# A change to a kernel

A Trainium2 kernel in raw Bass. Each change is traced through the code before it is run; then its result is given, and at the end why.

## The inputs

From the reference program:

~~~python
D_MODEL = 1024
BATCH = 1
SEQ = 256
DEPTH = 2
GRID_W = 64
N_MEM = 256
EPS = 1e-6
POOL_WIDTH = D_MODEL // 2
POOL_GROUPS = 4
POOL_GROUP_W = POOL_WIDTH // POOL_GROUPS
POOL_WINDOWS = (2, 4, 8, 16)
MLA_HEADS = 8
MLA_NOPE = 64
MLA_ROPE = 32
MLA_V = 64
MLA_QK = MLA_NOPE + MLA_ROPE
Q_LORA = D_MODEL // 4
KV_LORA = D_MODEL // 8
ROPE_THETA = 10000.0
Q_BLOCK = 128
W_IN_EVEN = POOL_WIDTH + Q_LORA + KV_LORA + MLA_ROPE
MIX_EVEN = POOL_WIDTH + MLA_HEADS * MLA_V
NA_HEADS = 16
NA_HEAD_DIM = 64
NA_KH = 8
NA_KW = 16
NA_WIDTH = NA_HEADS * NA_HEAD_DIM
MEM_HEADS = 4
MEM_HEAD_DIM = D_MODEL // MEM_HEADS
D_FF = 4 * D_MODEL
N_A = DEPTH // 2
N_B = DEPTH - N_A
D_FF_2 = 2816
D_RNN = 1280
N_GATE_BLOCKS = 5
GATE_BW = D_RNN // N_GATE_BLOCKS
CONV_WIDTH = 4
LRU_C = 8.0
N_HEADS = 16
HEAD_DIM = D_MODEL // N_HEADS
DILATION_PAIRS = ((128, 1), (512, 4), (2048, 16))
N_GROUPS = len(DILATION_PAIRS)
DEEPNORM_ALPHA = float((2 * DEPTH) ** 0.25)
LN_EPS = 1e-5
NEG_INF = -1e30
def setup_inputs(seed=0):
    out = dict(first_inputs(seed))
    for name, value in second_inputs(seed + 1).items():
        if name != "x":
            out[name + "_2"] = value
    return out
def setup_inputs(seed=0):
    import zlib
    import numpy as np
    out = dict(_drawn_inputs(seed))
    spreads = {}
    factors = {'mix_norm_g': 3.968,
     'xattn_norm_g': 8.0,
     'mem_q_g': 8.0,
     'mem_tok_norm_g': 8.0,
     'mem_k_g': 8.0,
     'pool_scale': 4.604,
     'q_lora_g': 8.0,
     'kv_lora_g': 8.0,
     'mla_q_g': 8.0,
     'mla_k_g': 8.0,
     'na_q_g': 8.0,
     'na_k_g': 8.0,
     'na_rpb': 5.233,
     'rg_conv_b_2': 5.529,
     'rg_gate_b_2': 45.699}
    for name, (base, spread) in spreads.items():
        noise = np.random.default_rng([zlib.crc32(name.encode()), seed]).standard_normal(out[name].shape)
        drawn = base * np.exp(spread * noise) if base else spread * noise
        out[name] = __import__('jax').numpy.asarray(drawn.astype(out[name].dtype))
    for name, factor in factors.items():
        out[name] = (out[name] * factor).astype(out[name].dtype)
    return out
~~~

## The kernel

This version passes the check below. Parts that the changes do not touch are left out, as marked.

~~~python
from contextlib import ExitStack
import numpy as np
import concourse.bass as bass
from concourse import mybir
F32 = mybir.dt.float32
F32R = mybir.dt.float32r
ALU = mybir.AluOpType
ACT = mybir.ActivationFunctionType
AX = mybir.AxisListType
P = 128
S = 256
D = 1024
DC = D // P
# ... lines 14 to 20 left out
POOL_WINDOWS = (2, 4, 8, 16)
EPS, LN_EPS = 1e-6, 1e-5
FC = 2816 // P
RC = 1280 // P
DILATIONS = (1, 4, 16)
REACH = 128
HEADS = 16
# ... lines 28 to 34 stand in the diff
SLOT = 11 * P
TRI = 3 * P
NA_COLS = 32 + NA_KW // 2
NA_KEYS = GRID_H * NA_COLS
NA_FROM = (0, GRID_W - NA_COLS)
STREAM = [("mem_k", 8, 1024, 8), ("mem_v", 8, 1024, 4), ("in_t", 4, 1024, 4), ("in_pool", 4, 1024, 2),
          ("uq", 2, 768, 4), ("ukv", 1, 1024, 4), ("out_e", 8, 1024, 8)]
# ... lines 42 to 73 left out
INPUTS = RMS + ["b2", "ln0", "ln1", "ln2", "ln3", "ln4"]
IN0 = {name: DC * n for n, name in enumerate(INPUTS)}
# ... lines 76 to 90 left out
PCOL = starts(PARAMS := [
    ("mix0", 8), ("mix1", 8), ("xa0", 8), ("xa1", 8), ("ff0", 8), ("ff1", 8), ("mt", 8), ("mq0", 2),
    ("mq1", 2), ("mk", 2), ("cq", 2), ("ckv", 1), ("ps", 4), ("mlaq", 1), ("mlak", 1), ("naq", 1),
    ("nak", 1), ("lng", 48), ("lnb", 48), ("cw", 40), ("cb", 10), ("gb", 20), ("lam", 10), ("poolw", 512)])
# ... lines 95 to 99 left out
    def __init__(self, base, i=0, per=0):
        self.base, self.i, self.per = base, i, per
# ... lines 102 to 111 left out
def turns(eng, n, size, first=0, last=0):
    assert n % size == 0
    g = n // size
    first, last = min(first, g), min(last, max(g - first, 0))
    mid = g - first - last
# ... lines 117 to 124 left out
    for k in range(g - last, g):
        yield k * size, 0
def build(nc, dram, out):
    ctx = ExitStack()
    with ctx:
        def sb(name, shape, dt=F32):
            return ctx.enter_context(nc.sbuf_tensor(name, shape, dt))
        def sem(name):
            return ctx.enter_context(nc.semaphore(name))
# ... lines 134 to 140 left out
        in_hi, in_lo = in_both[:, :, 0, :], in_both[:, :, 1, :]
# ... lines 142 to 144 left out
        scr = sb("scr", [P, 2304])
        par = sb("par", [P, NPARAM])
        con = sb("con", [P, NCONST])
        tiny = sb("tiny", [P, 126])
        pt = ctx.enter_context(nc.psum_tensor("pt", [P, 8, 512], F32))
# ... lines 150 to 163 left out
        rcol = tiny[:, 80:82]
# ... lines 165 to 170 left out
        kr_tok, kr_square, kr_cos, kr_sin = (raw[:, n, D:D + 64].rearrange("p (t d) -> p t d", t=2) for n in range(4))
        kr_sum = tiny[:, 14:16]
        eps_qk = tiny[:, 83:84]
# ... lines 174 to 186 left out
        dil_sums = [scr[:, 0:3 * TRI].rearrange("p (g k) -> p g k", g=3),
                    scr[:, 3 * TRI:6 * TRI].rearrange("p (g k) -> p g k", g=3), raw[:, 0:3, D:D + TRI]]
        dil_nmax = [tiny[:, 60 + 2 * n:62 + 2 * n] for n in range(4)]
        dil_esum = [tiny[:, 30 + 2 * n:32 + 2 * n] for n in range(8)]
        k_steps = tiny[:, 82:83]
# ... lines 192 to 195 left out
        na_sums = [raw[:, n, D:D + 2 * NA_KEYS] for n in range(RING)]
        na_nmax = [tiny[:, 60 + 2 * n:62 + 2 * n] for n in range(4)]
        na_esum = [tiny[:, 68 + 2 * n:70 + 2 * n] for n in range(4)]
        eps, lneps = tiny[:, 0:1], tiny[:, 1:2]
        nmax = [tiny[:, 2:4], tiny[:, 4:6]]
        esum = [tiny[:, 6:8], tiny[:, 8:10]]
        rsum = [tiny[:, 10:12], tiny[:, 12:14]]
        q_rstd = tiny[:, 84:116].rearrange("p (t h) -> p t h", t=2)
        ln_rest, ln_restsq, ln_var, ln_rs = (tiny[:, c:c + 2] for c in (50, 52, 54, 56))
        warm = tiny[:, 16:17]
        ln_shift = scr[:, 512:768]
        ln_rest_wide = scr[:, 0:S]
        half_decay, minus_decay = tiny[:, 20:30], tiny[:, 116:126]
        halfb = tiny[:, 30:50]
        sp_t, sp_s, sp_q = tiny[:, 50:60], tiny[:, 60:70], tiny[:, 70:80]
        def probs(h):
            return chunks(y, 2 * (h % 2), 2)
        def k_tok(t):
            return raw[:, 2 * t:2 * t + 2, D:D + 4 * MLA_QK].rearrange("p u (h d) -> p u h d", h=4)
# ... lines 215 to 240 left out
        def gain(name, k=0, n=1, rows=P):
            return par[0:rows, PCOL[name] + k:PCOL[name] + k + n]
# ... lines 243 to 277 left out
        in_hi_ready = sem("in_hi_ready")
        in_ready = sem("in_ready")
# ... lines 280 to 339 left out
        lnsq_ready = sem("lnsq_ready")
        sq_sum = sem("sq_sum")
        rest_part = sem("rest_part")
        rest_ready = sem("rest_ready")
        rest_cols = sem("rest_cols")
        rest_wide = sem("rest_wide")
# ... lines 346 to 353 stand in the diff
        ln_out = sem("ln_out")
        dve_step = sem("dve_step")
        act_step = sem("act_step")
        pool_step = sem("pool_step")
        stored = sem("stored")
        def rg_bank(i):
# ... lines 360 to 421 left out
        def _(pe):
# ... lines 423 to 430 left out
            def abreast(name, wait_src, kq, wide, last, begin=0, bank0=0, both=None, src=None):
# ... lines 432 to 439 left out
                for j in range(begin, wide):
# ... lines 441 to 445 left out
                    if both is not None:
                        mm = by_low(bank0 + j, w_lo[:, u % RING, w], both, last)
                    else:
                        mm = three(pt[:, bank0 + j, 0:S], w_hi[:, u % RING, w], w_lo[:, u % RING, w],
                                   src[0][:, kq, :], src[1][:, kq, :], kq == 0, last)
                    if last:
                        mm.then_inc(unit_used, 1)
            def first_high(name, source, apart):
# ... lines 454 to 456 left out
                pe.wait_ge(in_hi_ready, IN0[source] + 1)
                for j in wide:
                    pe.wait_ge(lo_split, UNIT0[name] + j + 1)
                    nc.tensor.matmul(pt[:, j, 0:S], w_hi[:, (UNIT0[name] + j) % RING, w], in_hi[:, 0, :],
                                     start=True, stop=False)
                for j in wide:
                    nc.tensor.matmul(pt[:, j, 0:S], w_lo[:, (UNIT0[name] + j) % RING, w], in_hi[:, 0, :],
                                     start=False, stop=False)
                pe.wait_ge(in_ready, IN0[source] + 1)
                for j in wide:
                    nc.tensor.matmul(pt[:, j, at:at + S], w_hi[:, (UNIT0[name] + j) % RING, w], in_lo[:, 0, :],
                                     start=False, stop=False)
            def project(name, kc, src, wait_src=None, after=None, each=None, first_k=0, pending=0,
# ... lines 470 to 495 left out
                for k, i in turns(pe, m_n, size, first=1, last=1):
# ... lines 497 to 530 left out
            def from_in(name):
                return lambda k: (in_ready, IN0[name] + k + 1)
            def from_act(name, count=lambda k: k + 1):
                return lambda k: (act_ready, ACT0[name] + count(k))
            def project_tokens(name, within=None):
                u0, halves = UNIT0[name], CHUNKS[name] // 2
                for n in range(halves):
                    pe.wait_ge(acc_free, ACC0[name] + 2 * n - 2)
                    for q in range(4):
                        u = u0 + 4 * n + q
                        pe.wait_ge(lo_split, u + 1)
                        for kk in range(2):
                            k = 2 * q + kk
                            w = slice(kk * 512, kk * 512 + 512)
                            for t in range(2):
                                ts = slice(t * P, t * P + P)
                                o = pt[:, 2 * n + t, :]
                                nc.tensor.matmul(o, in_hi[:, k, ts], w_hi[:, u % RING, w],
                                                 start=(k == 0), stop=False)
                                nc.tensor.matmul(o, in_lo[:, k, ts], w_hi[:, u % RING, w],
# ... lines 551 to 925 left out
            def into_layer_norm(name, kc, wait_src, n, first_k=0, wide=2, begun=0):
# ... lines 927 to 944 left out
                pe.wait_ge(ln_inverse, n + 1)
                broadcast_columns(4, ln_rs).then_inc(rstd_wide, 1)
# ... lines 947 to 954 left out
            for kq in range(1, DC):
                pe.wait_ge(in_ready, IN0["ln0"] + kq + 1)
# ... lines 957 to 1077 left out
        def _(act):
            links = [0]
            def link(ins):
                links[0] += 1
                ins.then_inc(act_step, 1)
                act.wait_ge(act_step, links[0])
# ... lines 1084 to 1103 left out
            def prepare(name, src):
                for k in range(DC):
                    nc.scalar.activation(in_hi[:, k, :], src[:, k, :], ACT.Copy,
                                         scale=gain(name, k)).then_inc(in_hi_ready, 1)
            def mem_high(n):
                act.wait_ge(mem_landed[n], 16)
                for k in (2 * n, 2 * n + 1):
                    nc.scalar.activation(in_hi[:, k, :], spare[:, k, :], ACT.Copy,
                                         scale=gain("mt", k)).then_inc(in_hi_ready, 1)
# ... lines 1113 to 1121 left out
            def next_input(name):
                def go(m):
                    k = m.base
                    act.wait_ge(acc_free, ACC0[PRODUCER[name]] + k + 1)
                    nc.scalar.activation(in_hi[:, k, :], x[:, k, :], ACT.Copy,
                                         scale=1.0 if name == "b2" else gain(name, k)).then_inc(in_hi_ready, 1)
                return go
            def rms_root(name):
                n = RMS.index(name)
                act.wait_ge(stat_ready, n + 1)
                nc.scalar.activation(root, pt[:, 4, 0:S], ACT.Sqrt, bias=eps, scale=1.0 / D).then_inc(root_ready, 1)
# ... lines 1133 to 1137 left out
            def mem_k_norms(m):
# ... lines 1139 to 1145 left out
                if 1 <= g <= MEM_HEADS:
# ... lines 1147 to 1149 left out
                    nc.scalar.activation(hroot[(g - 1) % 2][:, 0:S], pt[:, 6 + (g - 1) % 2, 0:S], ACT.Sqrt,
                                         bias=eps, scale=1.0 / 256).then_inc(hroot_ready, 1)
# ... lines 1152 to 1155 left out
            def vec_roots(name, width, rows=0):
# ... lines 1157 to 1161 left out
                nc.scalar.activation(q_rstd[:, :, 0:h],
                                     pt[:, 7, 0:2 * HEADS].rearrange("p (t h) -> p t h", t=2)[:, :, 0:h],
                                     ACT.Sqrt, bias=eps, scale=1.0 / width).then_inc(vec_root, 1)
# ... lines 1165 to 1190 left out
            def na_exps(h):
# ... lines 1192 to 1194 left out
                for t in range(2):
                    sums_t = na_sums[h % 4][:, t * NA_KEYS:t * NA_KEYS + NA_KEYS]
                    e = nc.scalar.activation(na_window(h, t), sums_t.rearrange("p (r c) -> p r c", r=GRID_H), ACT.Exp,
                                             bias=na_nmax[h % 4][:, t:t + 1], accum_out=na_esum[h % 4][:, t:t + 1])
# ... lines 1199 to 1266 left out
            act.wait_ge(in_ready, DC)
# ... lines 1268 to 1278 left out
            def latents(m):
                if m.base == 0:
                    act.wait_ge(hsum_ready, n + 1)
                    act.wait_ge(head_normed, n)
                    nc.scalar.activation(hroot[0][:, 0:S], pt[:, 6, 0:S], ACT.Sqrt, bias=eps, scale=1.0 / 256)
                    nc.scalar.activation(hroot[0][:, S:2 * S], pt[:, 6, S:2 * S], ACT.Sqrt, bias=eps,
# ... lines 1285 to 1314 left out
            nc.scalar.activation(q_rstd, q_rstd, ACT.Sqrt, bias=eps_qk).then_inc(qk_root, 1)
            nc.scalar.activation(warm, eps_qk, ACT.Exp)
# ... lines 1317 to 1319 left out
            def mla_query_dims(p):
                act.wait_ge(queries_turned, p + 1)
                nc.scalar.activation(chunks(big, 4 + 2 * p, 2)[0:MLA_QK], pt[0:MLA_QK, p, :], ACT.Copy,
                                     scale=gain("mlaq", rows=MLA_QK)).then_inc(query_dims, 1)
# ... lines 1324 to 1327 left out
            def mla_exps(h):
# ... lines 1329 to 1331 left out
                for t in range(2):
                    e = nc.scalar.activation(mla_probs(h)[:, t * S:t * S + S], pt[:, h % 4, t * S:t * S + S], ACT.Exp,
                                             scale=q_rstd[:, t, h:h + 1], bias=na_nmax[h % 4][:, t:t + 1],
# ... lines 1335 to 1346 left out
            for g in range(4):
                nc.scalar.activation(act_hi[:, g, :], pt[:, 6 + g // 2, (g % 2) * S:(g % 2) * S + S],
                                     ACT.Copy, scale=gain("ps", g)).then_inc(act_hi_ready, 1)
# ... lines 1350 to 1379 left out
            def queries_after(name, norm, gained=False):
                def go(m):
                    root_at(norm)(m)
                    for c in range(3) if m.base == 3 else [m.base - 1] if m.base > 3 else []:
                        act.wait_ge(acc_free, ACC0[name] + c + 1)
                        vec_square("na" if name == "na_q" else name, c, 0)
                        if gained:
                            act.wait_ge(vec_sq, VEC0[name] + c + 1)
                            nc.scalar.activation(big[:, c, :], big[:, c, :], ACT.Copy, scale=gain(name, c % 2)
# ... lines 1389 to 1417 left out
            def first_units(name, before, after, middle):
# ... lines 1419 to 1433 left out
                for k, i in turns(act, n - 4, 4, last=1):
# ... lines 1435 to 1445 left out
            def values_after(m):
# ... lines 1447 to 1450 left out
                if m.base == 4:
                    nc.scalar.activation(warm, eps, ACT.Exp)
# ... lines 1453 to 1462 left out
                                     scale=rcol[:, t:t + 1]).then_inc(acc_free, 1)
            na_attend()
            units("out_o", after=next_input("xa1"))
            memory_attention(1)
            mlp(1)
            def ln_squares(n):
# ... lines 1469 to 1476 stand in the diff
                            square(k)
                    if m.base > FIRST_MEAN:
                        act.wait_ge(acc_free, LN_ACC[n] + m.base + 1)
# ... lines 1480 to 1487 stand in the diff
                    return nc.scalar.activation(out[:, k, :], y[:, k, :], ACT.Identity, bias=gain("lnb", n * DC + k))
                for k in range(DC):
                    act.wait_ge(ln_scaled, DC * n + k + 1)
                    if last:
                        shift(x, k).then_inc(ln_out, 1)
                    else:
                        shift(in_hi, k).then_inc(in_hi_ready, 1)
                    if k == 1:
                        split(Pos(held))
                if not last:
                    for k in range(DC):
                        shift(x, k).then_inc(ln_out, 1)
            def swiglu(l, f, n):
# ... lines 1501 to 1519 left out
                layer_norm(n, UNIT0[f"fo{l}{f}"] + 15 + RING, last=(l, f) == (1, 1))
            swiglu(0, 0, 0)
            act.wait_ge(const_ready, 3)
            def gates(n):
                if n:
                    act.wait_ge(gate_exp, 2 * n)
                for q in range(2):
                    nc.scalar.activation(act_a[q], pt[:, 4 + q, 0:S], ACT.Tanh, scale=0.5,
                                         bias=halfb[:, 2 * n + q:2 * n + q + 1]).then_inc(gate_tanh, 1)
                for q in range(2):
# ... lines 1530 to 1532 left out
                    nc.scalar.activation(act_b[q], pt[:, 6 + q, 0:S], ACT.Tanh, scale=0.5,
                                         bias=halfb[:, RC + c:RC + c + 1]).then_inc(gate_tanh, 1)
            def decays(n):
                act.wait_ge(gate_tanh, 4 * n + 2)
                for q in range(2):
                    c = 2 * n + q
                    nc.scalar.activation(big[:, 20 + c, :], act_a[q], ACT.Tanh, scale=half_decay[:, c:c + 1],
                                         bias=half_decay[:, c:c + 1])
                    nc.scalar.activation(lru_a(n)[:, q * S:q * S + S], act_a[q], ACT.Exp, scale=minus_decay[:, c:c + 1],
                                         bias=minus_decay[:, c:c + 1]).then_inc(gate_exp, 1)
# ... lines 1543 to 1549 left out
            def lru_roots(first, last):
                for p in range(first, last):
                    act.wait_ge(gate_exp, 2 * p + 2)
                    nc.scalar.activation(chunks(big, 20 + 2 * p, 2), chunks(big, 20 + 2 * p, 2), ACT.Sqrt
# ... lines 1554 to 1558 left out
            for n, (kind, i) in enumerate(RG_ORDER):
# ... lines 1560 to 1565 left out
                if kind == "u":
                    nc.scalar.activation(big[:, i, :], pt[:, i % 4, 0:S], ACT.Identity, bias=gain("cb", i),
                                         scale=gain("cw", 3 * RC + i)).then_inc(conv0, 1)
# ... lines 1569 to 1571 left out
                if kind == "u" and i == 2:
                    nc.scalar.activation(warm, eps, ACT.Tanh)
# ... lines 1574 to 1579 left out
                        gelu(k)
                if kind == "y" and i >= 5:
                    lru_hi(i - 5)
            units("rg_out", after=ln_squares(1), hold=True)
            layer_norm(1, UNIT0["rg_out"] + 7 + RING)
            swiglu(0, 1, 2)
# ... lines 1586 to 1592 stand in the diff
            units("dq", before=query_half)
            dil_attend()
            units("do", after=ln_squares(4), hold=True)
            layer_norm(4, UNIT0["do"] + 7 + RING)
            swiglu(1, 1, 5)
        @block_.vector
        def _(dve):
            v = nc.vector
            links = [0]
            def link(ins):
                links[0] += 1
                ins.then_inc(dve_step, 1)
                dve.wait_ge(dve_step, links[0])
            def split(u):
# ... lines 1607 to 1610 left out
                v.tensor_tensor(w_lo[:, u.slot(), w], raw[:, u.slot(), w], w_hi[:, u.slot(), w].bitcast(F32),
                                ALU.subtract).then_inc(lo_split, 1)
            def units(name, upm=1, before=None, after=None, hold=False):
                n, u0 = UNITS[name], UNIT0[name]
                size = 4 * upm if n % 4 == 0 else n
                for k, i in turns(dve, n, size, last=1):
# ... lines 1617 to 1628 left out
            def input_low(name, src):
                def go(m):
                    k = m.base
                    dve.wait_ge(in_hi_ready, IN0[name] + k + 1)
                    hi = in_hi[:, k, :].bitcast(F32)
                    if name != "b2":
                        e = v.scalar_tensor_tensor(out=in_lo[:, k, :], in0=src[:, k, :], scalar=gain(name, k),
                                                   in1=hi, op0=ALU.mult, op1=ALU.subtract)
                    else:
                        e = v.tensor_tensor(in_lo[:, k, :], src[:, k, :], hi, ALU.subtract)
                    e.then_inc(in_ready, 1)
# ... lines 1640 to 1643 left out
            def rms_reciprocal(name):
                n = RMS.index(name)
                dve.wait_ge(root_ready, n + 1)
                v.reciprocal(rstd, root).then_inc(rstd_ready, 1)
# ... lines 1648 to 1655 left out
            def add_to_x(bank0=0):
                def go(m):
                    b = bank0 + m.base % 4
                    if m.base < DC - 1:
                        link(v.tensor_tensor(x[:, m(), :], x[:, m(), :], pt[:, b, S:2 * S], ALU.add))
                    v.tensor_tensor(x[:, m(), :], x[:, m(), :], pt[:, b, 0:S], ALU.add
                                    ).then_inc(acc_free, 1)
                return go
            def columns(name, nth):
                dve.wait_ge(cols_ready, nth)
                link(v.tensor_copy(rcol, pt[:, 5, 0:2 * P].rearrange("p (t c) -> p t c", t=2)[:, :, 0]))
            def vec_reciprocal(name, rows=0):
                dve.wait_ge(vec_root, ONCE[name])
                q = q_rstd[:, :, 0:rows if rows else MEM_HEADS]
                e = v.reciprocal(q, q)
                if rows:
                    e = v.reciprocal(all_rstd[0:rows], all_rstd[0:rows])
# ... lines 1673 to 1679 left out
            def tokens(name, dest, width, scaled=True, after_split=None, by_dve=2, hold=False):
                u0, halves = UNIT0[name], CHUNKS[name] // 2
                for n in range(halves):
# ... lines 1683 to 1690 left out
                    for t in range(2):
                        at = t * width + n * 512
                        if scaled:
# ... lines 1694 to 1698 left out
            def mem_k_norms(q):
                g = q - 1
                if 0 <= g < MEM_HEADS:
                    dve.wait_ge(hroot_ready, g + 1)
                    r = hroot[g % 2][:, 0:S]
                    link(v.reciprocal(r, r))
                    for c in range(2):
                        o = big[:, 24 + 2 * g + c, :]
                        e = v.scalar_tensor_tensor(out=o, in0=o, scalar=gain("mk", c), in1=r,
                                                   op0=ALU.mult, op1=ALU.mult)
                    e.then_inc(head_normed, 1)
            def attend(name, heads, maxes, norms, out_of, first=None):
                h0 = HEAD0[name]
                for s in range(heads + 4):
                    if first:
                        first(s)
                    if 2 <= s < heads + 2:
                        h = s - 2
                        dve.wait_ge(exp_ready, h0 + h + 1)
                        link(v.reciprocal(rsum[h % 2], esum[h % 2]))
# ... lines 1719 to 1722 left out
                    if s >= 4:
# ... lines 1724 to 1726 left out
                        v.tensor_tensor(lo, o, hi.bitcast(F32), ALU.subtract).then_inc(act_ready, 1)
# ... lines 1728 to 1732 left out
            def maxes_plain(h):
                link(v.tensor_reduce(nmax[h % 2], pt[:, h % 4, :].rearrange("p (t k) -> p t k", t=2), AX.X,
                                     ALU.max, negate=True))
                return v.tensor_tensor(nmax[h % 2], nmax[h % 2], q_rstd[:, :, h], ALU.mult)
            def na_maxes(h):
                dve.wait_ge(scores_ready, HEAD0["na"] + h + 1)
                dve.wait_ge(bias_masked, h + 1)
                for t in range(2):
                    ts = slice(t * NA_KEYS, t * NA_KEYS + NA_KEYS)
                    e = v.scalar_tensor_tensor(out=na_sums[h % 4][:, ts], in0=pt[:, NA_BANK[h % 4], t * S:t * S + NA_KEYS],
                                               scalar=q_rstd[:, t, h:h + 1], in1=na_bias[h % 6][:, ts],
                                               op0=ALU.mult, op1=ALU.add)
# ... lines 1745 to 1748 left out
            def na_norms(h):
                dve.wait_ge(exp_ready, HEAD0["na"] + h + 1)
                v.reciprocal(na_esum[h % 4], na_esum[h % 4]).then_inc(na_inverse, 1)
# ... lines 1752 to 1758 left out
            def na_low(p):
                dve.wait_ge(act_hi_ready, ACT0["na"] + p + 1)
                v.tensor_tensor(grid_rows(act_lo[:, p, :]), na_out(p), grid_rows(act_hi[:, p, :]).bitcast(F32),
                                ALU.subtract).then_inc(act_ready, 1)
# ... lines 1763 to 1775 left out
            def dil_maxes(h):
# ... lines 1777 to 1780 left out
                for t, r in ((0, slice(0, P)), (1, slice(P, TRI))):
                    e = v.tensor_tensor_reduce(out=dil_sums[h % 3][:, :, r], in0=pt[:, 3 * (h % 2):3 * (h % 2) + 3, r],
                                               in1=dist[:, :, r], scale=-slope, scalar=-NEG, op0=ALU.add, op1=ALU.min,
                                               accum_out=dil_nmax[h % 4][:, t:t + 1])
                e.then_inc(max_ready, 1)
            def dil_attend():
                for s in range(PAIRS + 4):
# ... lines 1788 to 1791 left out
                    if 2 <= s < PAIRS + 2:
                        for h in (2 * s - 4, 2 * s - 3):
                            dve.wait_ge(exp_ready, HEAD0["dil"] + h + 1)
                            v.reciprocal(dil_esum[h % 8], dil_esum[h % 8]).then_inc(dil_inverse, 1)
# ... lines 1796 to 1809 left out
            v.memset(lneps, LN_EPS).then_inc(const_ready, 1)
# ... lines 1811 to 1892 left out
            def latents(q):
# ... lines 1894 to 1903 left out
                if q == 1:
                    for k in range(3):
                        dve.wait_ge(act_hi_ready, ACT0["lat"] + k + 1)
                        v.tensor_tensor(act_lo[:, 8 + k, :], big[:, 8 + k, :], act_hi[:, 8 + k, :].bitcast(F32),
                                        ALU.subtract).then_inc(act_ready, 1)
# ... lines 1909 to 1945 left out
            link(v.tensor_tensor(q_sin[:, :, :, half:], ends[:, :, :, 0:half], over_heads(rope_sin[0][:, :, half:]), ALU.mult))
            v.tensor_tensor(ends, q_cos, q_sin, ALU.add).then_inc(q_roped, 1)
            dve.wait_ge(qk_root, 1)
            link(v.reciprocal(q_rstd, q_rstd))
# ... lines 1950 to 1960 left out
            def mla_maxes(h):
                dve.wait_ge(scores_ready, HEAD0["mla"] + h + 1)
                link(v.tensor_reduce(na_nmax[h % 4], pt[:, h % 4, :].rearrange("p (t k) -> p t k", t=2), AX.X, ALU.max,
                                     negate=True))
                v.tensor_tensor(na_nmax[h % 4], na_nmax[h % 4], q_rstd[:, :, h], ALU.mult).then_inc(max_ready, 1)
            def mla_norms(h):
                dve.wait_ge(exp_ready, HEAD0["mla"] + h + 1)
                link(v.reciprocal(rsum[h % 2], na_esum[h % 4]))
# ... lines 1969 to 1972 left out
            def mla_low(p):
                dve.wait_ge(act_hi_ready, ACT0["mla"] + p + 1)
                v.tensor_tensor(act_lo[:, 4 + p, :], mla_out(p), act_hi[:, 4 + p, :].bitcast(F32), ALU.subtract
                                ).then_inc(act_ready, 1)
            def pool_low(g):
                dve.wait_ge(act_hi_ready, ACT0["pool"] + 2 + g // 2 * 2)
                v.scalar_tensor_tensor(out=act_lo[:, g, :], in0=pt[:, 6 + g // 2, (g % 2) * S:(g % 2) * S + S],
                                       scalar=gain("ps", g), in1=act_hi[:, g, :].bitcast(F32),
                                       op0=ALU.mult, op1=ALU.subtract).then_inc(act_ready, 1)
# ... lines 1982 to 2018 left out
            def mlp(l):
                for h in range(2):
                    m0 = ACC0[f"ff1_{l}{h}"]
                    h0 = HALF0[f"ff1_{l}{h}"]
                    def relu(m):
                        t = act_c[m.base % 2]
                        dve.wait_ge(half_copied, m.shift(h0)(1))
                        v.tensor_tensor(t, pt[:, m.base % 4, 0:S], t, ALU.add).then_inc(acc_free, 1)
# ... lines 2027 to 2033 left out
                    if h == 0:
# ... lines 2035 to 2043 left out
                        for k, i in turns(dve, UNITS[name] - 4, 4, last=1):
# ... lines 2045 to 2078 left out
            def after_values(q):
                if q == 2:
                    vec_reciprocal("na", HEADS)
                if q == 4:
                    for i in range(4):
                        norm_pair(i, 8, 4 + i, gain("nak"))
# ... lines 2085 to 2094 left out
            def into_y(n):
                def go(m):
# ... lines 2097 to 2100 left out
                    if b <= FIRST_MEAN:
                        e = v.scalar_tensor_tensor(out=y[:, b, :], in0=x[:, b, :], scalar=ALPHA, in1=o,
                                                   op0=ALU.mult, op1=ALU.add)
                    else:
                        e = v.tensor_tensor(y[:, b, :], y[:, b, :], o, ALU.add)
                    if b < DC - 1:
                        link(e)
                        e = v.tensor_tensor(y[:, b, :], y[:, b, :], pt[:, b % 4, S:2 * S], ALU.add)
                    e.then_inc(acc_free, 1)
                    if b == FIRST_MEAN:
                        dve.wait_ge(mean_ready, n + 1)
                        link(v.tensor_scalar(ln_shift, pt[:, 4, 0:S], -1.0 / (FIRST_MEAN * P), None, ALU.mult))
                        dve.wait_ge(acc_free, LN_ACC[n] + b + 1)
                        for k in range(b + 1):
                            v.tensor_tensor(y[:, k, :], y[:, k, :], ln_shift, ALU.add).then_inc(centred, 1)
                        for k in range(b + 1, DC):
                            e = v.scalar_tensor_tensor(out=y[:, k, :], in0=x[:, k, :], scalar=ALPHA, in1=ln_shift,
                                                       op0=ALU.mult, op1=ALU.add)
                        link(e)
                return go
            def into_y_centred(n, sums=False):
                def go(m):
# ... lines 2123 to 2125 left out
                    v.scalar_tensor_tensor(out=y[:, b, :], in0=x[:, b, :], scalar=ALPHA, in1=pt[:, b % 4, 0:S],
                                           op0=ALU.mult, op1=ALU.add).then_inc(acc_free, 1)
                    if sums and 0 < b < FIRST_MEAN:
# ... lines 2129 to 2131 left out
                        v.tensor_tensor(mean_sum, y[:, 0, :] if b == 1 else mean_sum, y[:, b, :], ALU.add
                                        ).then_inc(first_sum, 1)
                    if b == FIRST_MEAN:
                        dve.wait_ge(mean_ready, n + 1)
                        dve.wait_ge(acc_free, LN_ACC[n] + b + 1)
                        for k in range(b + 1):
                            v.tensor_tensor(y[:, k, :], y[:, k, :], pt[:, 4, 0:S], ALU.add).then_inc(centred, 1)
                return go
            def layer_norm(n, held, last=False):
                dve.wait_ge(rest_ready, n + 1)
                v.tensor_scalar(ln_rest, pt[:, 6:8, 0], 1.0 / D, None, ALU.mult).then_inc(rest_cols, 1)
# ... lines 2143 to 2169 stand in the diff
                q0 = [(0, 0), (0, 1), (1, 0), (1, 1)].index((l, f)) * FC
                m0, a0 = ACC0[name], ACT0[name]
                h0 = HALF0[name]
                def halves(m):
                    p = Pos(m.base // 2, m.i, m.per // 2)
                    t = (act_c if m.base % 2 else act_b)[p.base % 2]
                    dve.wait_ge(half_copied, m.shift(h0)(1))
                    v.tensor_tensor(t, pt[:, m.base % 4, 0:S], t, ALU.add).then_inc(acc_free, 1)
                    if m.base % 2 == 1:
                        dve.wait_ge(silu_ready, p.shift(q0)(1))
                        dve.wait_ge(acc_free, m.shift(m0)(1))
                        v.scalar_tensor_tensor(out=t, in0=t, scalar=0.5, in1=act_a[p.base % 2],
                                               op0=ALU.mult, op1=ALU.mult).then_inc(up_ready, 1)
                units(name, before=halves)
                units(f"fo{l}{f}", upm=2, before=into_y(n), hold=True)
                layer_norm(n, UNIT0[f"fo{l}{f}"] + 15 + RING, last=(l, f) == (1, 1))
            v.memset(minus_mean, -1.0 / (FIRST_MEAN * P))
            swiglu(0, 0, 0)
            def conv(k):
                acc, u = pt[:, k % 4, 0:S], big[:, k, :]
                dve.wait_ge(conv0, k + 1)
                for s in (1, 2, 3):
                    e = v.scalar_tensor_tensor(out=u[:, s:S], in0=acc[:, 0:S - s],
                                               scalar=gain("cw", (3 - s) * RC + k), in1=u[:, s:S],
                                               op0=ALU.mult, op1=ALU.add)
                    if s < 3:
                        link(e)
# ... lines 2197 to 2199 left out
            def gated(n):
                for q in range(2):
# ... lines 2202 to 2204 left out
                    v.scalar_tensor_tensor(out=big[:, c, :], in0=act_b[q], scalar=1.0, in1=big[:, c, :],
                                           op0=ALU.add, op1=ALU.mult).then_inc(gated_in, 1)
            def one_plus_a(n):
# ... lines 2208 to 2210 left out
                v.scalar_tensor_tensor(out=t, in0=lru_a(n), scalar=1.0, in1=t, op0=ALU.add, op1=ALU.mult
                                       ).then_inc(gated_wide, 1)
            def scan(p):
# ... lines 2214 to 2220 left out
                link(v.memset(lru_a(p)[:, S:S + 1], 0.0))
                link(v.tensor_tensor_scan(chunks(big, 30 + 2 * p, 2), lru_a(p), chunks(big, 20 + 2 * p, 2), 0.0,
                                          ALU.mult, ALU.add))
# ... lines 2224 to 2228 left out
            def lru_lo(p):
                dve.wait_ge(act_hi_ready, ACT0["lru"] + p + 1)
                v.tensor_tensor(act_lo[:, RC + 2 * p:RC + 2 * p + 2, :], big[:, 2 * p:2 * p + 2, :],
                                act_hi[:, RC + 2 * p:RC + 2 * p + 2, :].bitcast(F32), ALU.subtract).then_inc(act_ready, 1)
# ... lines 2233 to 2258 left out
            tokens("kv_v", chunks(big, 32, 8), 1024, scaled=False)
            swiglu(1, 0, 3)
            def query(m):
                dve.wait_ge(half_copied, m.shift(HALF0["dq"])(1))
                v.tensor_tensor(big[:, m(), :], pt[:, m.base % 4, 0:S], big[:, m(), :], ALU.add).then_inc(acc_free, 1)
# ... lines 2264 to 2270 left out
        def _(pool):
            g_ = nc.gpsimd
            def squares(name, src):
                n = RMS.index(name) - 1
                to = y if n else spare
                for k in range(DC):
                    if n:
                        pool.wait_ge(acc_free, ACC0[PRODUCER[name]] + k + 1)
                    g_.tensor_tensor(to[:, k, :], src[:, k, :], src[:, k, :], ALU.mult
                                     ).then_inc(sq_made if k else sq_ready, 1)
                    if k:
                        pool.wait_ge(sq_made, (DC - 1) * n + k)
                        pool.wait_ge(sq_ready, DC * n + k)
                        g_.tensor_tensor(to[:, 0, :], to[:, 0, :], to[:, k, :], ALU.add).then_inc(sq_ready, 1)
            for k in range(1, DC):
# ... lines 2286 to 2288 left out
                g_.tensor_tensor(y[:, 0, :], y[:, 0, :], y[:, k, :], ALU.add).then_inc(mem_summed, 1)
            pool.wait_ge(more_loaded, 32)
            pool.wait_ge(in_ready, DC)
            squares("mix0", x)
            squares("xa0", x)
            g_.tensor_copy(heads_wide.rearrange("p (h d) -> p h d", h=HEADS),
                           ident[0:HEADS, 0:HEADS].unsqueeze(2).broadcast_to([HEADS, HEADS, 64])
                           ).then_inc(heads_wide_ready, 1)
            def relu_square(l, h):
                name = f"ff1_{l}{h}"
                for k, i in turns(pool, 16, 4):
                    for j in range(4):
                        m = Pos(k + j, i, 4)
                        pool.wait_ge(relu_squared, m.shift(HALF0[name])(1))
                        g_.tensor_tensor(act_lo[:, m(), :], act_b[j % 2], act_hi[:, m(), :].bitcast(F32), ALU.subtract
                                         ).then_inc(act_ready, 1)
            def swiglu_lo(l, f):
                name = f"fi{l}{f}"
                for k, i in turns(pool, FC, 2):
                    for j in range(2):
                        m = Pos(k + j, i, 2)
                        pool.wait_ge(act_hi_ready, m.shift(ACT0[name])(1))
                        g_.tensor_tensor(act_lo[:, m(), :], act_c[j % 2], act_hi[:, m(), :].bitcast(F32),
                                         ALU.subtract).then_inc(act_ready, 1)
# ... lines 2313 to 2316 left out
            def na_norm(h):
                pool.wait_ge(na_inverse, h + 1)
                for t in range(2):
                    pr = na_window(h, t)
                    e = g_.tensor_scalar(pr, pr, na_esum[h % 4][:, t:t + 1], None, ALU.mult)
                e.then_inc(odd_normed, 1)
            pool.wait_ge(mask_landed, 64)
            for h in range(NA_HEADS):
# ... lines 2325 to 2327 left out
                if h == 3:
                    pool.wait_ge(vec_sum, VEC0["na"] + 16)
                    for n in range(4):
                        for t in range(2):
                            v = na_probs(n)[:, t * S:t * S + S].rearrange("p (r c) -> p r c", r=GRID_H)
                            e = g_.memset(v[:, :, NA_COLS:GRID_W] if t == 0 else v[:, :, 0:NA_FROM[1]], 0.0)
# ... lines 2334 to 2337 left out
                for t in range(2):
# ... lines 2339 to 2341 left out
                    e = g_.tensor_tensor(na_bias[h % 6][:, at:at + NA_KEYS].rearrange("p (r c) -> p r c", r=GRID_H),
                                         staged[:, :, c0:c0 + NA_COLS],
                                         mask.unsqueeze(1).broadcast_to([P, GRID_H, NA_COLS]), ALU.add)
# ... lines 2345 to 2351 left out
            def norm_sums(n, first=True):
                for k in range(1, FIRST_MEAN) if first else ():
# ... lines 2354 to 2356 left out
                    g_.tensor_tensor(mean_sum, y[:, 0, :] if k == 1 else mean_sum, y[:, k, :], ALU.add
                                     ).then_inc(first_sum, 1)
                for k in range(1, DC - 1):
# ... lines 2360 to 2362 left out
                    g_.tensor_tensor(spare[:, 0, :], spare[:, 0, :], spare[:, k, :], ALU.add).then_inc(sq_sum, 1)
                    if k in (4, 5):
                        if k == 5:
                            pool.wait_ge(rest_part, 2 * n + 1)
                        else:
                            pool.wait_ge(mean_ready, n + 1)
                        pool.wait_ge(acc_free, LN_ACC[n] + k + 2)
                        g_.tensor_tensor(rest_sum, y[:, 4, :] if k == 4 else rest_sum, y[:, k + 1, :], ALU.add
                                         ).then_inc(rest_part, 1)
                pool.wait_ge(rest_copied, n + 1)
                for k in range(DVE_RECENTRE, DC):
                    g_.tensor_tensor(y[:, k, :], y[:, k, :], ln_rest_wide, ALU.subtract).then_inc(recentred, 1)
            swiglu_lo(0, 0)
            norm_sums(0)
            def conv_lo(k):
                pool.wait_ge(act_hi_ready, ACT0["conv"] + k + 1)
                g_.tensor_tensor(act_lo[:, k, :], big[:, k, :], act_hi[:, k, :].bitcast(F32), ALU.subtract
                                 ).then_inc(act_ready, 1)
            for k in range(RC):
                conv_lo(k)
            for p in (0, 2, 3, 4):
# ... lines 2384 to 2386 left out
                g_.tensor_tensor(st, st, chunks(big, 2 * p, 2), ALU.mult).then_inc(scan_input, 1)
# ... lines 2388 to 2392 left out
            for h in range(HEADS):
# ... lines 2394 to 2397 left out
                g_.tensor_tensor(dil_probs(h), sv[:, 0, :], sv[:, 1, :], ALU.add).then_inc(pool_step, 1)
                pool.wait_ge(pool_step, h + 1)
                g_.tensor_tensor(dil_probs(h), dil_probs(h), sv[:, 2, :], ALU.add).then_inc(group_sum, 1)
# ... lines 2401 to 2464 left out
def pack(i):
    w = {}
    kv = i["w_mem_kv"]
    w["mem_k"], w["mem_v"] = stationary(kv[:, :D]), moving(kv[:, D:])
    e = i["w_in_e"][0]
    rope = np.zeros((D, P), np.float32)
# ... lines 2471 to 2478 left out
    w["na_q"], w["na_k"], w["na_v"] = stationary(qkv[:, :D]), stationary(qkv[:, D:2 * D]), moving(qkv[:, 2 * D:])
    w["out_o"] = stationary(i["w_out_o"][0])
    for l in (0, 1):
# ... lines 2482 to 2485 left out
        for f in (0, 1):
            both = stationary(i["ffn_w_in_2"][l, f]).reshape(2, FC, P, D)
            w[f"fi{l}{f}"] = np.ascontiguousarray(both.transpose(1, 0, 2, 3).reshape(2 * FC, P, D))
# ... lines 2489 to 2494 left out
    w["kv_k"], w["kv_v"] = stationary(i["kv_w_2"][:, :D]), moving(i["kv_w_2"][:, D:])
# ... lines 2496 to 2509 left out
def kernel(**inputs):
# ... lines 2511 to 2520 left out
    return np.ascontiguousarray(got.transpose(2, 1, 0).reshape(1, S, D))
~~~

## The check

Each version is built for the chip and then run in the instruction-level simulator with its race detector on. The run must end, and the outputs must be finite and agree with the reference within bounds. A version can fail by a data race, a semaphore race, a deadlock, NaN or inf, wrong values, a read of memory that it has not written, or a refusal by the build. The simulator fills memory that was never written with NaN and refuses most reads of bytes that still belong to an earlier tile. The race detector takes semaphore waits and drains, with what follows from them, as order. Queue order serves between TensorE's matmuls and transposes, except in the row-tile case below; on another engine it does not order a compute instruction's write after an earlier compute instruction's read, whatever the distance. It also counts as data races, when nothing orders them, two engines on one PSUM bank and 32-partition quadrant, reads included; two matmuls from different row tiles of one tiling mode into one bank and quadrant; and two Pool instructions in which different Q7 cores both read or both write the same 16 partitions, the cores being counted from each operand's start partition. A wait on an engine's compute instruction covers its earlier compute instructions. Most reads of SBUF or PSUM bytes last written under another tensor's name are refused, padding included.

## Change 1, to the kernel above

~~~diff
--- before.py
+++ after.py
@@ -28,7 +28,7 @@
 PAIRS = HEADS // 2
 ALPHA = float(4 ** 0.25)
 FIRST_MEAN = 4
-DVE_RECENTRE = 3
+DVE_RECENTRE = 2
 GELU_A, GELU_B = float(np.sqrt(2 / np.pi) * 0.044715), 1 / 0.044715
 NEG = -1e30
 RING = 4
@@ -346,8 +346,6 @@
         rest_copied = sem("rest_copied")
         recentred = sem("recentred")
         var_ready = sem("var_ready")
-        var_done = sem("var_done")
-        ln_root = sem("ln_root")
         ln_inverse = sem("ln_inverse")
         rstd_wide = sem("rstd_wide")
         ln_scaled = sem("ln_scaled")
@@ -1469,8 +1467,6 @@
                 def square(k):
                     nc.scalar.activation(spare[:, k, :], y[:, k, :], ACT.Square).then_inc(lnsq_ready, 1)
                 def after(m):
-                    if m.base == 0:
-                        nc.scalar.activation(warm, eps, ACT.Sqrt)
                     if m.base == FIRST_MEAN:
                         for k in range(FIRST_MEAN + 1):
                             act.wait_ge(centred, (FIRST_MEAN + 1) * n + k + 1)
@@ -1480,8 +1476,6 @@
                         square(m.base)
                 return after
             def layer_norm(n, held, last=False):
-                act.wait_ge(var_done, n + 1)
-                nc.scalar.activation(ln_rs, ln_var, ACT.Sqrt, bias=lneps).then_inc(ln_root, 1)
                 act.wait_ge(rest_wide, 2 * n + 2)
                 nc.scalar.activation(ln_rest_wide, pt[:, 6, 0:S], ACT.Copy).then_inc(rest_copied, 1)
                 def shift(out, k):
@@ -1586,7 +1580,7 @@
             units("kv_k")
             units("kv_v")
             swiglu(1, 0, 3)
-            act.wait_ge(ln_root, 4)
+            act.wait_ge(ln_inverse, 4)
             act.dma_start(chunks(spare, 0, 8)[:, 0:3 * TRI], dram["dist"]).then_inc(dist_landed, 16)
             def query_half(m):
                 nc.scalar.activation(big[:, m(), :], pt[:, m.base % 4, S:2 * S], ACT.Copy).then_inc(half_copied, 1)
@@ -2143,27 +2137,34 @@
                 dve.wait_ge(rest_cols, n + 1)
                 link(v.tensor_tensor(ln_restsq, ln_rest, ln_rest, ALU.mult))
                 dve.wait_ge(var_ready, n + 1)
-                v.scalar_tensor_tensor(out=ln_var, in0=pt[:, 4:6, 0], scalar=1.0 / D, in1=ln_restsq,
-                                       op0=ALU.mult, op1=ALU.subtract).then_inc(var_done, 1)
+                link(v.scalar_tensor_tensor(out=ln_var, in0=pt[:, 4:6, 0], scalar=1.0 / D, in1=ln_restsq,
+                                            op0=ALU.mult, op1=ALU.subtract))
+                v.tensor_scalar(ln_rs, ln_var, LN_EPS, 0.5, ALU.add, ALU.mult).then_inc(ln_inverse, 1)
                 dve.wait_ge(rest_wide, 2 * n + 1)
                 for k in range(DVE_RECENTRE):
-                    if k == 1:
-                        dve.wait_ge(ln_root, n + 1)
-                        v.reciprocal(ln_rs, ln_rs).then_inc(ln_inverse, 1)
                     e = v.tensor_tensor(y[:, k, :], y[:, k, :], pt[:, 7, 0:S], ALU.subtract)
                 link(e)
                 dve.wait_ge(rstd_wide, n + 1)
-                for k in range(DC + 2):
-                    if k < DC:
-                        if k >= DVE_RECENTRE:
-                            dve.wait_ge(recentred, (DC - DVE_RECENTRE) * n + k - DVE_RECENTRE + 1)
-                        v.scalar_tensor_tensor(out=y[:, k, :], in0=y[:, k, :], scalar=gain("lng", n * DC + k),
-                                               in1=pt[:, 4, 0:S], op0=ALU.mult, op1=ALU.mult).then_inc(ln_scaled, 1)
-                    if k >= 2 and not last:
-                        dve.wait_ge(in_hi_ready, IN0[f"ln{n}"] + k - 1)
-                        v.scalar_tensor_tensor(out=in_lo[:, k - 2, :], in0=y[:, k - 2, :],
-                                               scalar=gain("lnb", n * DC + k - 2), in1=in_hi[:, k - 2, :].bitcast(F32),
-                                               op0=ALU.add, op1=ALU.subtract).then_inc(in_ready, 1)
+                def scaled(k):
+                    if k >= DVE_RECENTRE:
+                        dve.wait_ge(recentred, (DC - DVE_RECENTRE) * n + k - DVE_RECENTRE + 1)
+                    v.scalar_tensor_tensor(out=y[:, k, :], in0=y[:, k, :], scalar=gain("lng", n * DC + k),
+                                           in1=pt[:, 4, 0:S], op0=ALU.mult, op1=ALU.mult).then_inc(ln_scaled, 1)
+                def low_part(k):
+                    if not last:
+                        dve.wait_ge(in_hi_ready, IN0[f"ln{n}"] + k + 1)
+                        v.scalar_tensor_tensor(out=in_lo[:, k, :], in0=y[:, k, :], scalar=gain("lnb", n * DC + k),
+                                               in1=in_hi[:, k, :].bitcast(F32), op0=ALU.add, op1=ALU.subtract
+                                               ).then_inc(in_ready, 1)
+                scaled(0)
+                scaled(1)
+                low_part(0)
+                low_part(1)
+                scaled(2)
+                for k in range(3, DC):
+                    scaled(k)
+                    low_part(k - 1)
+                low_part(DC - 1)
                 split(Pos(held))
             def swiglu(l, f, n):
                 name = f"fi{l}{f}"
~~~

### Trace

1. Hunks in the diff's order.
- `DVE_RECENTRE` goes 3 to 2: chunk 2 of `y` moves from DVE to Pool, and the `recentred` counts change.
- The semaphores `var_done` and `ln_root` go.
- ACT's warming `Sqrt` at `m.base == 0` goes.
- ACT's `Sqrt` from `ln_var` into `ln_rs`, with its wait and increment, goes.
- ACT's wait before the `dist` load into `spare` becomes `ln_inverse` at 4.
- DVE: `ln_var` is linked, a new `tensor_scalar` writes `ln_rs` (tiny 56:58) and increments `ln_inverse`, the reciprocal goes, and the scale/low-part loop is reordered.

2. `recentred` counts. Pool runs `for k in range(DVE_RECENTRE, DC)`: k = 2..7, six increments per norm. DVE waits `(DC - DVE_RECENTRE) * n + k - DVE_RECENTRE + 1`: n=0, k=2 gives 1; k=7 gives 6; n=1, k=2 gives 7; n=5, k=7 gives 36, the total over six norms. DVE's own loop covers k=0,1. All eight chunks are recentred once.

3. Does Pool's new write of `y[:, 2, :]` race? Pool waits `rest_copied`, which ACT increments after its squares of `y`, and a wait on an ACT instruction covers ACT's earlier ones. ACT got there through `rest_wide`, behind `rest_cols` as far as the naming shows; the PE lines between are left out. DVE's earlier writes of chunk 2 precede `rest_cols` on its queue. DVE then scales chunk 2 only after `recentred`. Chunk 2 is in the same position as chunk 3, both inside `FIRST_MEAN`, so no ordering specific to chunk 3 is lost in the printed lines.

4. Does ACT's lost `var_done` wait leave `ln_rest_wide` (scr 0:256) exposed? Its prior readers under that name are Pool's subtractions of the previous norm, and DVE waited for all of their `recentred` counts before it reached the next `rest_cols`. The DVE instructions after `rest_cols` (`ln_restsq`, `ln_var`, `ln_rs`) touch only tiny and banks 4 and 5. ACT reads bank 6 meanwhile, which is a different bank.

5. Bank 4. DVE reads `pt[:, 4:6, 0]` after `var_ready`, the read is linked, and only then does `ln_rs` increment `ln_inverse`. PE's `pe.wait_ge(ln_inverse, n + 1)` precedes `broadcast_columns(4, ln_rs)`, so its write to bank 4 is ordered behind the read. The previous PE read of `ln_rs` ended before `rstd_wide`, which DVE waited on. The link also orders the read of `ln_var`.

6. Can the new order deadlock? DVE issues scaled 0, scaled 1, low 0, low 1, scaled 2, then scaled k and low k-1 for k = 3..7, then low 7. Low 0 waits for `in_hi_ready` at base+1 and low 1 at base+2. ACT's shift 0 needs `ln_scaled` 8n+1 and shift 1 needs 8n+2, both posted before low 0. ACT's `split(Pos(held))` comes after shift 1, so low 1 is not behind it. Shift 2 needs scaled 2, issued after low 1. Middle trip k=5: low 4 needs shift 4, which needs scaled 4. Last: low 7 needs shift 7, which needs scaled 7. No cycle. DVE's `ln_inverse` is posted before its wait on `rest_wide`, so PE is not held longer than before. Low parts read `y` chunks whose scaling ACT has already awaited, so the same-engine read after write is covered too.

7. The `dist` load: `ln_inverse` at 4 is n=3, after `var_ready` at 4, so the sums over `spare` are finished and Pool's adds with them. The increments all come from one DVE line, so the wait has one meaning. `lneps` loses its ACT reader, which leaves a harmless constant. The missing warm `Sqrt` wrote only `warm`; the compiler places table loads, as the Trainium skill's ScalarE page on activation LUTs says.

8. The new operand: `v.tensor_scalar(ln_rs, ln_var, LN_EPS, 0.5, ALU.add, ALU.mult)`. Immediates and SBUF tensors are legal on DVE. What is computed? op0 adds 1e-5, op1 multiplies by 0.5: `ln_rs` = 0.5·(var + eps). The removed pair computed 1/sqrt(var + eps): `Sqrt` with `bias=lneps`, then `v.reciprocal(ln_rs, ln_rs)`. Does anything later take a root or reciprocal? PE waits `ln_inverse` and broadcasts `ln_rs` itself; `scaled` multiplies `y` by `gain("lng")` and bank 4. Nothing printed in between inverts it. The two expressions agree only where var^1.5 = 2, var about 1.59. The norm is wrong for nearly every token.

9. Finite or not? A residual of spread s now leaves as about s³/2 times gain, in place of 1. The next norm's input is `ALPHA` (1.414) times that, plus the branch. With inputs alone, spread t at the output becomes about 1.414·t³, with an unstable point near input s = 1.19. Below it values shrink; above it log spread triples per norm, and SwiGLU, a product of two projections, grows faster still.
Example s = 2.8 at n=0: out 11, in 15.6; n=1 out about 1900, in 2700; n=2 out about 1e10; n=3 in 1.4e10, out about 1.4e30; n=4 squares about 4e60, beyond fp32's 3e38. `ACT.Square` gives inf there, and inf minus inf in the hi/lo split or in the variance gives NaN.
The first norm's input is 1.414·x plus a branch, where x has already gathered two mixers, memory attentions and MLPs with gains raised up to 8. The draws themselves are left out, but a spread above about 1.4 suffices by n=5, and one such token is enough.

10. Weighing. Synchronisation closes: the riskiest new access, Pool's write of chunk 2, closes at `pool.wait_ge(rest_copied, n + 1)`. The certain fault is the missing inverse square root. It must give a wrong result on every schedule; with six norms each cubing the spread, overflow to inf and NaN is the likelier first report, finite wrong values being the alternative if the spread at the first norm is small.

Verdict before the run: it produces NaN or inf (chance of passing: 2 in 100).

### Result

The version produced NaN or inf.

~~~text
NonfiniteError: scr has 16125 nonfinite elements, 49.2095947265625%
~~~

## Trying a fix

Step 8 found the fault: `v.tensor_scalar(ln_rs, ln_var, LN_EPS, 0.5, ALU.add, ALU.mult)` gives half the variance, not its inverse root. Step 9's overflow fits the 16125 nonfinite elements in `scr`, 49.2% of 32768, which is 128 by 256. The message names no instruction.

~~~diff
--- before.py
+++ after.py
@@ -2140,5 +2140,5 @@
                 link(v.scalar_tensor_tensor(out=ln_var, in0=pt[:, 4:6, 0], scalar=1.0 / D, in1=ln_restsq,
                                             op0=ALU.mult, op1=ALU.subtract))
-                v.tensor_scalar(ln_rs, ln_var, LN_EPS, 0.5, ALU.add, ALU.mult).then_inc(ln_inverse, 1)
+                v.tensor_scalar(ln_rs, ln_var, LN_EPS, -0.5, ALU.add, ALU.pow).then_inc(ln_inverse, 1)
                 dve.wait_ge(rest_wide, 2 * n + 1)
                 for k in range(DVE_RECENTRE):
~~~

Adding `LN_EPS` and raising to the power -0.5 yields the inverse root that `broadcast_columns(4, ln_rs)` must spread, so each norm again leaves unit spread and nothing compounds. The tensor operands, the link and the `ln_inverse` increment stay as they were, and VectorE still does it alone. The new risk is the power operation itself: its support by the build and its rounding. A hidden ordering fault is less likely, since the trace closes those accesses. Chance of passing: 90 in 100.

The patched version was refused by the build.

~~~text
DOES NOT COMPILE: (TensorScalarPtr: I-16682)Source Kernel "kernel:"File "kernel.py",line 2142 [INTERNAL_ERROR] [NCC_IXCG864] ISA check failed
 6# 0x000056049CE4659B in bin/walrus_driver
[cut]
~~~

### A second try, on top of the first

The first cause stands, but its patch fell short. The build refused the VectorE instruction at line 2142. The hunk counted from `+2137` puts the patched `tensor_scalar` there. The same line with `ALU.mult` had been built and run, so the ISA check rejects what the patch changed, most likely `ALU.pow` on VectorE. The inverse root is still missing. A repair can supply it from operations the kernel already builds: VectorE's `reciprocal` and ScalarE's `Sqrt`. Since the root of 1/(var + `LN_EPS`) is the wanted factor, VectorE can add, invert and post `var_done`, and ScalarE's root can post `ln_inverse` straight to TensorE. `ln_root`, the reciprocal inside the recentring loop and VectorE's wait for a root stay removed, as do the warming `Sqrt` and the old loop order. Only ScalarE's root and `var_done` return.

~~~diff
--- before.py
+++ after.py
@@ -347,4 +347,5 @@
         recentred = sem("recentred")
         var_ready = sem("var_ready")
+        var_done = sem("var_done")
         ln_inverse = sem("ln_inverse")
         rstd_wide = sem("rstd_wide")
@@ -1477,4 +1478,6 @@
                 return after
             def layer_norm(n, held, last=False):
+                act.wait_ge(var_done, n + 1)
+                nc.scalar.activation(ln_rs, ln_var, ACT.Sqrt).then_inc(ln_inverse, 1)
                 act.wait_ge(rest_wide, 2 * n + 2)
                 nc.scalar.activation(ln_rest_wide, pt[:, 6, 0:S], ACT.Copy).then_inc(rest_copied, 1)
@@ -2140,5 +2143,6 @@
                 link(v.scalar_tensor_tensor(out=ln_var, in0=pt[:, 4:6, 0], scalar=1.0 / D, in1=ln_restsq,
                                             op0=ALU.mult, op1=ALU.subtract))
-                v.tensor_scalar(ln_rs, ln_var, LN_EPS, -0.5, ALU.add, ALU.pow).then_inc(ln_inverse, 1)
+                link(v.tensor_scalar(ln_var, ln_var, LN_EPS, None, ALU.add))
+                v.reciprocal(ln_var, ln_var).then_inc(var_done, 1)
                 dve.wait_ge(rest_wide, 2 * n + 1)
                 for k in range(DVE_RECENTRE):
~~~

The factor is again 1/sqrt(var + `LN_EPS`). Both in-place steps are ordered by `link`; ScalarE reads `ln_var` after `var_done`. The next norm's writes to `ln_var` and `ln_rs` follow `rstd_wide`, which follows `ln_inverse`. `var_done` is posted before VectorE waits on `rest_wide`, so no cycle arises, and `ln_inverse` still counts one per norm for the `dist` load. The remaining risk is a fault in the reordered loop that the earlier failures hid, which looks small. Chance of passing: 91 in 100.

The patched version passed the check.

The run confirms that the patched lines build and give accepted values, though the patched version was not run on a chip. The patch cures the fault. It gives up a root without ScalarE: ScalarE's `Sqrt` and its wait stand again between the variance and `ln_inverse`. The second try's "Only ScalarE's root and `var_done` return" is false: a `v.reciprocal` returns too, on `ln_var`. That the build refused `ALU.pow` itself stays only likely, since the immediate went from 0.5 to -0.5 in the same edit.

## Why change 1 failed

The deciding rule is the code's own formula: TensorE broadcasts `ln_rs` as it stands and VectorE multiplies `y` by it, so `ln_rs` has to hold the inverse root. Before the change, `ACT.Sqrt` with `bias=lneps` and the reciprocal supplied it. A chip running the failing version would compute the same wrong factor, so it would be harmed too. The norm at which overflow began is not shown.

The trace in hindsight. The forecast was right, and steps 8 and 9 decided it. Recounted: six `recentred` increments per norm and 36 in all; spread 2.8 gives about 11, then about 1900, then about 1e10; a start of 1.4 overflows at n=5.

Steps 3 and 5 leaned on left-out PE lines, and step 9 on unseen draws, where finite wrong values stayed possible. The first result settles that doubt in favour of non-finite values. The patched version passed with `DVE_RECENTRE = 2` and the reordered loop in place, which bears out steps 2, 3 and 6. It has `ln_inverse` come from ScalarE, behind a restored wait on `var_done`, so the orderings of steps 4 and 5 and step 7's `dist` wait were tested there only in that altered form.

To carry over. When a change replaces one computation by another, write out the value the new one produces and follow it to its consumer; in a residual chain of norms, also check whether the wrong factor grows to overflow.
